# A change to a kernel

A Trainium2 kernel in Tile for eight cores. Each change is traced through the code before it is run; then its result is given, and at the end why.

## The inputs

From the reference program:

~~~python
D_MODEL = 1024
BATCH = 1
SEQ = 1024
DEPTH = 1
MEM_LEN = 256
SSM_WIDTH = D_MODEL // 2
SSM_GROUP = 16
SSM_GROUPS = SSM_WIDTH // SSM_GROUP
SSM_STATE = 64
SSM_LOG_STEP_MIN = math.log(1e-3)
SSM_LOG_STEP_MAX = math.log(1e-1)
GLA_WIDTH = D_MODEL - SSM_WIDTH
GLA_HEADS = 4
GLA_DV = GLA_WIDTH // GLA_HEADS
GLA_DK = GLA_DV // 2
GLA_KEY_WIDTH = GLA_HEADS * GLA_DK
GLA_GATE_RANK = 16
GLA_TAU = 16.0
GLA_CHUNK = 16
MIX_WIDTH = SSM_WIDTH + GLA_WIDTH
IN_COLS = SSM_WIDTH + 2 * GLA_KEY_WIDTH + 2 * GLA_WIDTH + GLA_GATE_RANK
MEM_HEADS = 4
MEM_HEAD_DIM = D_MODEL // MEM_HEADS
D_FF = 4 * D_MODEL
DN_ALPHA = (2.0 * DEPTH) ** 0.25
DN_BETA = (8.0 * DEPTH) ** -0.25
LN_EPS = 1e-5
kernel_name = "hybrid_s5_gla_memxattn_deepnorm"
~~~

## The kernel

This version passes the check below. Parts that the changes do not touch are left out, as marked.

~~~python
import math
import ml_dtypes
import numpy as np
import concourse.bass as bass
from concourse import mybir
F32 = mybir.dt.float32
BF16 = mybir.dt.bfloat16
F16 = mybir.dt.float16
U16 = mybir.dt.uint16
ACT = mybir.ActivationFunctionType
ALU = mybir.AluOpType
AX = mybir.AxisListType
ALPHA = 2.0 ** 0.25
EPS = 1e-5
GROUPS = [list(range(8))]
NM = 9 + 128
def input_shard_spec():
    every = ("core_a", "core_b", "hbm")
    grouped = {
        k: (None, every, None) for k in ("ssm_lam_re", "ssm_lam_im", "ssm_d")
    }
    grouped.update(
# ... lines 23 to 29 left out
    }
def bc(ap, axis, n):
    a = ap.unsqueeze(axis)
    shape = list(a.shape)
    shape[axis] = n
    return a.to_broadcast(shape)
def kernel(tc, ins, outs):
# ... lines 37 to 48 left out
    tt, tp = p[None, :], p[:, None]
    def between(lo, hi):
        return ((tp > lo) & (tp <= hi)).astype(np.float32)
    dm = [between(tt // 16 * 16 + 7, tt) - between(tt, tt // 16 * 16 + 7)]
# ... lines 53 to 58 left out
    mult = np.concatenate([np.arange(9), 8 * np.arange(128)]).astype(np.float32)
# ... lines 60 to 66 left out
    with ExitStack() as es:
        cst = es.enter_context(tc.sbuf_pool(name="cst", bufs=1))
        wp = es.enter_context(tc.sbuf_pool(name="wp", bufs=1))
        big = es.enter_context(tc.sbuf_pool(name="big", bufs=5))
        wk = es.enter_context(tc.sbuf_pool(name="wk", bufs=1))
        sm = es.enter_context(tc.sbuf_pool(name="sm", bufs=2))
        ps = es.enter_context(tc.psum_pool(name="ps", bufs=1))
        es_a = ExitStack()
        wa = es_a.enter_context(tc.sbuf_pool(name="wa", bufs=1))
        def bank(dtype=F32, shape=(128, 512)):
            return ps.tile(list(shape), dtype, name="bank", tag="bank", bufs=4)
        def acc1(n, shape=(128, 512)):
            return ps.tile(list(shape), F32, name="acc%d" % n, tag="acc%d" % n, bufs=1)
        def trb(dt=BF16):
            return ps.tile([128, 8, 128], dt, name="trb", tag="trb", bufs=2)
        def after(later, first, sync=False):
            tc.add_manual_dep(later.ins, first.ins.name, mybir.DependencyInfo(
                mybir.DependencyClass.Sync if sync else mybir.DependencyClass.NoSync, mybir.DependencyReason.DATA),
                reason="order")
        zero = cst.tile([128, 512], BF16, name="zero")
        mhalf = cst.tile([128, 4], F32, name="mhalf")
        ones = cst.tile([128, 128], F32, name="ones")
        Sh = wa.tile([128, 2, 2, 132], BF16, name="Sh")
# ... lines 90 to 93 left out
        dummy = cst.tile([128, 1], F32, name="dummy")
        V, G, A, PE = nc.vector, nc.gpsimd, nc.scalar, nc.tensor
        def table(func):
            A.activation(dummy[:], zero[:, 0:1], func)
        def warm(n):
            t = bank()
            for _ in range(n):
                PE.matmul(t[:], zero[:, 0:128], zero[:], start=True, stop=True)
        vecs = [("emb_ln_g", 8), ("emb_ln_b", 8), ("mem_ln_g", 8), ("mem_ln_b", 8), ("ln1_g", 8),
                ("ln1_b", 8), ("ln2_g", 8), ("ln2_b", 8), ("b_glu", 4), ("gla_norm_g", 4)]
        col, r0 = {}, 0
        prow0 = cst.tile([16, 128], BF16, name="prow0")
        prow1 = cst.tile([56, 128], BF16, name="prow1")
        pload = {}
        for n, (k, m) in enumerate(vecs):
# ... lines 109 to 114 left out
            r0 += m
        def load_vec(k, eng):
            return eng.dma_start(out=pload[k][0], in_=pload[k][1])
        x_sb = wa.tile([128, 1024], BF16, name="x_sb")
        lr_b = cst.tile([128, 2], BF16, name="lr_b")
        li_b = cst.tile([128, 2], BF16, name="li_b")
        ls_b = cst.tile([128, 4], BF16, name="ls_b")
        multb = cst.tile([128, NM], F32, name="multb")
        cb = cst.tile([128, 896], U16, name="cb")
        bb = cst.tile([128, 2, 2, 16], BF16, name="bb")
        cc0 = cst.tile([64, 2, 64], BF16, name="cc0")
        wgu = cst.tile([17, 256], BF16, name="wgu")
        dsk = cst.tile([128, 1], BF16, name="dsk")
        dmx = cst.tile([128, 6, 128], U16, name="dmx")
        dmat = dmx[:].rearrange("p a b -> p (a b)").bitcast(BF16)
        pidm = cst.tile([128, 8], F32, name="pidm")
        ident = cb[:, 0:128].bitcast(BF16)
        mk = cb[:, 128:384]
        sel = cb[:, 384:896].bitcast(BF16).rearrange("p (h a b) -> p h a b", h=2, a=2)
        st_v = "(q a) s -> (a s) q"
        A.dma_start(out=ls_b[:], in_=ins["ssm_log_step"][0:1, :].to_broadcast([128, 4]))
        A.dma_start(out=li_b[:], in_=ins["ssm_lam_im"][0].rearrange(st_v, a=2))
        A.dma_start(out=cb[:, 0:384], in_=cb_d[:, 0:384])
        A.dma_start(out=multb[:], in_=mult_d[0:1, :].to_broadcast([128, NM]))
# ... lines 139 to 142 left out
        for ri, sfx in enumerate(("re", "im")):
            G.dma_start(out=bb[:, ri], in_=ins["ssm_b_" + sfx][0].rearrange("(q a) s h -> (a s) q h", a=2))
        w_in = ins["w_in"][0].rearrange("(k p) c -> p k c", p=128)
        win_a = big.tile([128, 8, 1024], BF16, name="win_a", tag="w")
        win_u, win_qk = win_a[:, :, 0:512], win_a[:, :, 512:1024]
        win_b = big.tile([128, 8, 1024], BF16, name="win_b", tag="w")
        win_v, win_r = win_b[:, :, 0:512], win_b[:, :, 512:1024]
        win_g = wp.tile([128, 8, 16], BF16, name="win_g")
        issued = []
        def load(dst, src):
            d = nc.sync.dma_start(out=dst, in_=src)
            if len(issued) >= 4:
                tc.add_manual_dep(d.ins, issued[-4].ins.name, mybir.DependencyInfo(
                    mybir.DependencyClass.Sync, mybir.DependencyReason.DATA), reason="few loads in flight")
            issued.append(d)
        def load2(dst, src, n=4):
            w = dst.shape[1] // n
            for h in range(n):
                load(dst[:, h * w:h * w + w], src[:, h * w:h * w + w])
        load2(win_u, w_in[:, :, 0:512], 2)
        for ri, sfx in enumerate(("re", "im")):
# ... lines 164 to 173 left out
        mem_sb = wa.tile([128, 2, 1024], BF16, name="mem_sb")
        load2(mem_sb[:], ins["mem"][0].rearrange("(a p) d -> p a d", p=128), 2)
        wkv = wp.tile([128, 8, 256], BF16, name="wkv")
        load2(wkv[:], ins["w_mkv"][0].rearrange("(k p) c -> p k c", p=128), 2)
        wglu = wp.tile([128, 4, 512], BF16, name="wglu")
        load2(wglu[:], ins["w_glu"][0].rearrange("(k p) c -> p k c", p=128), 2)
        def load_big(src, name, pool=None):
            t = (pool or big).tile([128, 8, 1024], BF16, name=name, tag="w")
            load2(t, src, 8)
            return t
        kp = "(k p) c -> p k c"
        w_out = load_big(ins["w_out"][0].rearrange(kp, p=128), "w_out")
        w_mq = load_big(ins["w_mq"][0].rearrange(kp, p=128), "w_mq")
        w_mo = load_big(ins["w_mo"][0].rearrange(kp, p=128), "w_mo")
        ff1_d = ins["w_ff1"][0].rearrange(kp, p=128)
        ff2_d = ins["w_ff2"][0].rearrange(kp, p=128)
        g3 = cst.tile([128, 1024], BF16, name="g3")
        b3 = cst.tile([128, 1024], BF16, name="b3")
        def ln_norm(halves, eps, between=None, dve=False):
            st = sm.tile([128, 2, 6], F32, name="ln_st")
            for h in range(2):
                V.bn_stats(st[:, h], halves[h])
            mv = sm.tile([128, 2], F32, name="ln_mv")
            V.bn_aggr(mv[:], st[:].rearrange("p a b -> p (a b)"))
            rs = sm.tile([128, 2], F32, name="ln_rs")
            V.tensor_scalar(mv[:, 1:2], mv[:, 1:2], eps, None, ALU.add)
            G.tensor_tensor(rs[:, 0:1], mv[:, 1:2], mhalf[:, 0:1], ALU.pow)
            if between is not None:
                between()
            xh = sm.tile([128, 1024], F16, name="ln_xh")
            if not dve:
                V.tensor_scalar(rs[:, 1:2], mv[:, 0:1], rs[:, 0:1], -1.0, ALU.mult, ALU.mult)
                A.activation(xh[:, 512:1024], halves[1], ACT.Identity, bias=rs[:, 1:2], scale=rs[:, 0:1])
            for h in range(2 if dve else 1):
                V.tensor_scalar(xh[:, h * 512:h * 512 + 512], halves[h], mv[:, 0:1], rs[:, 0:1], ALU.subtract, ALU.mult)
            return xh
        def to_T(xh, g, b, name, dst=None):
            t = [trb(F16), trb(F16)]
            for k in range(8):
                PE.transpose(t[k % 2][:, k, :], xh[:, k * 128:(k + 1) * 128], idh[:])
            h = dst if dst is not None else wk.tile([128, 8, 128], F16, name=name, tag={"h2T": "yT"}.get(name, name))[:]
            for k in range(8):
                gc = pcol[:, col[g] + k:col[g] + k + 1]
                bcl = pcol[:, col[b] + k:col[b] + k + 1]
                if k % 2 == 0:
                    V.tensor_scalar(h[:, k, :], t[0][:, k, :], gc, bcl, ALU.mult, ALU.add)
                else:
                    A.activation(h[:, k, :], t[1][:, k, :], ACT.Identity, bias=bcl, scale=gc)
            return h
        uT = wk.tile([128, 8, 64], BF16, name="uT")
        kvg = wk.tile([128, 8, 512], F16, name="kvg")
        NU = 256 + 4
        stg = wk.tile([128, 8, NU], BF16, name="stg")
        gR = wk.tile([128, 8, 64], BF16, name="gR")
        NOUT = 4
        OW = 1024 // NOUT
        es1 = ExitStack()
        cc = es1.enter_context(tc.collective(replica_groups=GROUPS, sems=4,
                                             shared_outs=[uT[:], kvg[:], stg[:], gR[:]]))
        sems = cc.sems
        ms = ExitStack()
        ET = mybir.EngineType
        ms.enter_context(tc.manual_schedule(engines={ET.PE, ET.DVE, ET.Activation, ET.Pool, ET.SP}))
        glr = wa.tile([17, 128], F16, name="glr")
        G.memset(glr[:], 1.0)
        EXt = wa.tile([128, 2, 1216], BF16, name="EX")
        CXt = wa.tile([128, 2, 1216], BF16, name="CX")
        rho = wa.tile([128, 2, 2, 128], F32, name="rho")
# ... lines 242 to 244 left out
        idh = cst.tile([128, 128], F16, name="idh")
        pcol = cst.tile([128, 96], F32, name="pcol")
        def small(name, shape=(128, 2)):
            return cst.tile(list(shape), F32, name=name)
# ... lines 249 to 251 left out
        MAGIC = 1.5 * 2.0 ** 23
        C1 = 6.28125
        C2 = 2 * math.pi - 6.28125
        mg = wa.tile([128, 2, 9], F32, name="mg")
        def s5_scalars():
            V.tensor_copy(idh[:], ident)
            V.tensor_copy(lr[:], lr_b[:])
# ... lines 259 to 285 left out
        qx = wa.tile([128, 2, 2, 128], BF16, name="qx")
# ... lines 287 to 290 left out
        G.dma_start(out=pidm[:], in_=pid_d[bass.ds(pid, 1), :].to_broadcast([128, 8]))
        ang = wa.tile([128, 2, 2, NM], F32, name="ang", tag="f2", bufs=5)
        angt = wa.tile([128, 2, 2, NM], F32, name="angt", tag="f2", bufs=5)
        hT = to_T(xh, "emb_ln_g", "emb_ln_b", "hT")
# ... lines 295 to 299 left out
        sc_t = wa.tile([128, 2, 2, NM], F32, name="sc_t")
# ... lines 301 to 305 left out
        uS = wa.tile([128, 8, 64], BF16, name="uS")
# ... lines 307 to 312 left out
        cc.remote_dma_broadcast_einops(uT[:], uS[:], remote_sem=sems[0], rearrange="R p S f -> S p R f")
        cc.wait_inc(sems[0], 16, acquire=[uT[:]])
        for k in ("ln1_g", "ln1_b", "ln2_g", "ln2_b"):
            load_vec(k, G)
        G.dma_start(out=cb[:, 384:896], in_=cb_d[:, 384:896])
        A.activation(sc_t[:], ang[:], ACT.Sin, scale=6.2831845)
        pC = bank(BF16, (128, 1024))
        for ri in range(2):
# ... lines 321 to 326 left out
        Cs = wa.tile([128, 2, 2, 16], F32, name="Cs")
# ... lines 328 to 331 left out
        Cn = wa.tile([128, 2, 2, 16], F32, name="Cn")
        V.tensor_scalar(Cn[:], Cs[:], -1.0, None, ALU.mult)
        PW = wa.tile([128, 2, 2, 9], F32, name="PW")
# ... lines 335 to 346 left out
        Bd = wa.tile([128, 2, 2, 16], F32, name="Bd")
        tb = [wa.tile([128, 2, 16], F32, name="tb%d" % n) for n in range(4)]
# ... lines 349 to 356 left out
        kT = wa.tile([128, 2, 128], BF16, name="kT")
        for n in range(2):
            if n == 1:
                pG = bank(F32, (128, 512))
                PE.matmul(pG[:, 0:256], glr[:], wgu[:], start=True, stop=True)
                ga = wa.tile([128, 256], F32, name="ga")
                gk = wa.tile([128, 256], F32, name="gk")
                gkh = wa.tile([128, 2, 256], BF16, name="gkh")
# ... lines 365 to 378 left out
        EX, CX = (t[:, :, 0:1152].rearrange("p r (q k c) -> p r q k c", q=2, c=64) for t in (EXt, CXt))
        w1, w2, w3, w4 = (wa.tile([128, 2, 9, 16], F32, name="w%d" % n) for n in range(1, 5))
        def spread(V, w1, w2, dst, ri, s0, nk, a_r, a_i, x0, x1, op):
            V.tensor_tensor(w1[:, :, 0:nk], bc(a_r, 3, 16), bc(x0, 2, nk), ALU.mult)
            V.tensor_tensor(w2[:, :, 0:nk], bc(a_i, 3, 16), bc(x1, 2, nk), ALU.mult)
            for g2 in range(2):
                pr = slice(g2 * 64, g2 * 64 + 64)
                dv = dst[pr, ri].rearrange("p (q f) -> p q f", q=2)[:, :, s0 * 64:(s0 + nk) * 64]
                dv = dv.rearrange("p q (k c) -> p q k c", c=64)[:, :, :, g2 * 16:g2 * 16 + 16]
                V.tensor_tensor(dv, w1[pr, :, 0:nk], w2[pr, :, 0:nk], op)
        er, ei = PW[:, 0, :, 0:8], PW[:, 1, :, 0:8]
        dd = cst.tile([128, 2, 64], BF16, name="dd")
# ... lines 391 to 398 left out
        WX = wk.tile([128, 4, 2, 2, 128], BF16, name="WX", tag="A8")
        for b4 in range(2):
            wx_t = trb()
            for n in range(8):
                i2, ri, q = b4 * 2 + n // 4, (n // 2) % 2, n % 2
                PE.transpose(wx_t[:, n, :], EX[:, ri, q, 1 + 2 * i2:3 + 2 * i2, :].rearrange("p k c -> p (k c)"), ident)
            (V.tensor_copy if b4 else A.copy)(WX[:, b4 * 2:b4 * 2 + 2].rearrange("p a b c d -> p (a b c) d"), wx_t[:])
        spread(V, w1, w2, CXt, 0, 0, 9, PW[:, 0], PW[:, 1], Cs[:, 0], Cs[:, 1], ALU.subtract)
        pv = bank()
        for k in range(8):
            PE.matmul(pv[:], hT[:, k, :], win_v[:, k, :], start=(k == 0), stop=(k == 7))
        v = wa.tile([128, 4, 128], BF16, name="v")
        A.copy(v[:].rearrange("p a b -> p (a b)"), pv[:])
        E = wa.tile([128, 7, 2, 128], BF16, name="E")
        stS = wk.tile([128, NU], BF16, name="stS")
        pB = bank(F32, (128, 2, 2, 128))
        for hp in range(2):
            for n in range(2):
                PE.matmul(pB[:, hp].rearrange("p a b -> p (a b)"), gkh[:, n, hp * 128:hp * 128 + 128], dmat[:, 512:768],
                          start=(n == 0), stop=(n == 1))
        A.activation(E[:, 5:7].rearrange("p a h b -> p h a b"), pB[:], ACT.Exp)
        Fq = wa.tile([128, 5, 2, 2, 128], BF16, name="Fq")
        Fk = wa.tile([128, 5, 2, 128], BF16, name="Fk")
        for hp in range(2):
            pD = bank(F32, (128, 4, 128))
            for n in range(2):
                PE.matmul(pD[:].rearrange("p a b -> p (a b)"), gkh[:, n, hp * 128:hp * 128 + 128], dmat[:, 0:512],
                          start=(n == 0), stop=(n == 1))
            A.activation(E[:, 0, hp], pD[:, 0], ACT.Exp)
            A.activation(E[:, 1, hp], pD[:, 0], ACT.Exp, scale=-1.0)
            A.activation(E[:, 2:5, hp], pD[:, 1:4], ACT.Exp)
        V.tensor_copy(stS[:, 256:258], pB[:, :, 0, 127])
        V.tensor_tensor(Fk[:, 4], kT[:], E[:, 6], ALU.mult)
        V.tensor_tensor(stS[:, 258:260], pB[:, :, 0, 127], stS[:, 256:258], ALU.subtract)
        tk = trb()
        for hp in range(2):
            PE.transpose(tk[:, hp, :], Fk[:, 4, hp, :], ident)
        khat = wa.tile([128, 2, 128], BF16, name="khat")
        V.tensor_copy(khat[:], tk[:, 0:2, :])
        pU = bank(F32, (128, 2, 128))
        for h in range(4):
            hq, o = h // 2, (h % 2) * 64
            PE.matmul(pU[o:o + 64, hq, :], khat[:, hq, o:o + 64], v[:, h, :], start=True, stop=True)
        A.copy(stS[:, 0:256].rearrange("p (a b) -> p a b", a=2), pU[:])
        cc.remote_dma_broadcast_einops(stg[:], stS[:], remote_sem=sems[1], repeat="R p f -> S p R f")
        cc.wait_inc(sems[1], 16, acquire=[stg[:]])
        G.memset(Fq[:, 3].bitcast(F32), 0.0)
        G.memset(Fk[:, 3].bitcast(F32), 0.0)
        sc = wa.tile([128, 4, 128], BF16, name="sc")
        G.memset(sc[:], 0.0)
        V.tensor_tensor(Fq[:, 0], qx[:], bc(E[:, 0], 2, 2), ALU.mult)
        V.tensor_tensor(Fk[:, 0], kT[:], E[:, 1], ALU.mult)
        uj = uT[:].rearrange("p r (c i) -> p i (r c)", i=4)
        pX = bank(F32, (128, 2, 2, 128))
        for q in range(2):
            for ri in range(2):
                for i2 in range(4):
                    PE.matmul(pX[:, q, ri, :], WX[:, i2, ri, q, :], uj[:, 3 - i2, :], start=(i2 == 0), stop=(i2 == 3))
        pr_ = bank()
        for k in range(8):
            PE.matmul(pr_[:], hT[:, k, :], win_r[:, k, :], start=(k == 0), stop=(k == 7))
        r_sb = wa.tile([128, 512], F32, name="r_sb", tag="x_sb")
        A.copy(r_sb[:], pr_[:])
        ff1.append(load_big(ff1_d[:, :, 1024:2048], "ff1_1"))
        pt = bank(BF16, (128, 1024))
        PE.transpose(pt[:, 0:56], prow1[:], ident[0:56, 0:56])
        pK = bank(F32, (128, 4, 2, 64))
        for dl in range(4):
            for par in range(2):
# ... lines 468 to 471 left out
                if dl == 0:
                    PE.matmul(pK[:, 0, par, :], ident, dd[:, par], start=False, stop=True)
        KD = wa.tile([128, 4, 128], BF16, name="KD")
        A.copy(KD[:].rearrange("p a b -> p (a b)"), pK[:].rearrange("p a b c -> p (a b c)"))
        p0 = bank(F32, (128, 4, 128))
        for hp in range(2):
            hs = slice(2 * hp, 2 * hp + 2)
            PE.matmul(p0[:, hs, :], Fk[:, 0, hp, :], Fq[:, 0, hp], start=True, stop=True)
        py = acc1(1, (128, 4, 128))
        for dl in range(4):
            PE.matmul(py[:, dl:4, :], KD[:, dl, :], uj[:, 0:4 - dl, :], start=(dl == 0), stop=False,
                      skip_group_check=True)
        cosT = sc_t[:, 1, :, 9:NM]
        sinT = sc_t[:, 0, :, 9:NM]
        z1 = wa.tile([128, 2, 2, 128], F32, name="z1", tag="f2", bufs=5)
        z2 = wa.tile([128, 2, 2, 128], F32, name="z2", tag="f2", bufs=5)
        Z = wa.tile([128, 2, 2, 128], F32, name="Z", tag="f2", bufs=5)
        Sg = wa.tile([128, 2, 2, 128], F32, name="Sg", tag="f2", bufs=5)
        fl = "p a b c -> p (a b c)"
        V.tensor_tensor(z1[:], pX[:], bc(cosT, 2, 2), ALU.mult)
        V.tensor_tensor(z2[:], pX[:], bc(sinT, 2, 2), ALU.mult)
        V.tensor_tensor(Z[:, :, 0], z1[:, :, 0], z2[:, :, 1], ALU.add)
        V.tensor_tensor(Z[:, :, 1], z1[:, :, 1], z2[:, :, 0], ALU.subtract)
        V.tensor_tensor_scan(Sg[:].rearrange(fl), rho[:].rearrange(fl), Z[:].rearrange(fl), 0.0, ALU.mult, ALU.add)
        V.tensor_tensor(Fq[:, 4], qx[:], bc(E[:, 5], 2, 2), ALU.mult)
        V.tensor_tensor(z1[:], Sg[:], bc(cosT, 2, 2), ALU.mult)
        V.tensor_tensor(z2[:], Sg[:], bc(sinT, 2, 2), ALU.mult)
        Bl_all = wk.tile([128, 2, 8], F32, name="Bl_all")
        Bcum = wk.tile([128, 2, 8], F32, name="Bcum")
        V.tensor_tensor(Bl_all[:], stg[:, :, 256:258].rearrange("p r a -> p a r"),
                        stg[:, :, 258:260].rearrange("p r a -> p a r"), ALU.add)
        V.tensor_tensor(Bl_all[:], Bl_all[:], bc(pidm[:], 1, 2), ALU.mult)
        for hp in range(2):
# ... lines 505 to 507 left out
        table(ACT.Gelu_apprx_tanh)
        V.tensor_tensor(Sh[:, :, 0, 4:132], z1[:, :, 0], z2[:, :, 1], ALU.subtract)
        V.tensor_tensor(Sh[:, :, 1, 4:132], z1[:, :, 1], z2[:, :, 0], ALU.add)
        V.tensor_copy(pcol[:, 32:88], pt[:, 0:56])
        for n, s in enumerate((64, 32, 16)):
            cv = "p a (c t) -> p a c t"
            for hp in range(2):
                qv = Fq[:, 1 + n, hp].rearrange(cv, t=2 * s)[:, :, :, s:2 * s]
                xv = qx[:, hp].rearrange(cv, t=2 * s)[:, :, :, s:2 * s]
                ev = bc(E[:, 2 + n, hp].rearrange("p (c t) -> p c t", t=2 * s)[:, :, s:2 * s], 1, 2)
                G.tensor_tensor(qv, xv, ev, ALU.mult)
            def left(t):
                return t.rearrange(cv, t=2 * s)[:, :, :, 0:s]
            G.tensor_tensor(left(Fk[:, 1 + n]), left(kT[:]), left(E[:, 2 + n]), ALU.mult)
        for m in range(4):
            for n in range(4):
                ri, q = n // 2, n % 2
                PE.matmul(py[:, m, :], CX[:, ri, q, 2 * m + 1:2 * m + 3, :].rearrange("p k c -> p (k c)"),
                          Sh[:, q, ri, 3:131], start=False, stop=(n == 3), skip_group_check=True)
        gS = wa.tile([128, 8, 64], BF16, name="gS")
        A.activation(gS[:].rearrange("p s (c j) -> p j (s c)", j=4), py[:], ACT.Gelu_apprx_tanh)
        cc.remote_dma_broadcast_einops(gR[:], gS[:], remote_sem=sems[2], rearrange="R p S f -> S p R f")
        cc.wait_inc(sems[2], 16, acquire=[gR[:]])
        p1 = bank(F32, (128, 4, 128))
        PE.matmul(p1[:].rearrange("p a b -> p (a b)"), zero[:, 0:128], Fq[:, 0].rearrange("p a b c -> p (a b c)"),
                  start=True, stop=False, skip_group_check=True)
        for hp in range(2):
            hs = slice(2 * hp, 2 * hp + 2)
            PE.matmul(p1[0:64, hs, 64:128], Fk[:, 1, hp, 0:64], Fq[:, 1, hp, :, 64:128], start=False, stop=True,
                      skip_group_check=True)
        for hp in range(2):
# ... lines 539 to 543 left out
            for c in range(4):
                a = 32 * c
                PE.matmul(p1[a:a + 32, hs, a:a + 32], Fk[:, 3, hp, a:a + 32], Fq[:, 3, hp, :, a:a + 32],
                          start=False, stop=True, skip_group_check=True)
        V.copy_predicated(sc[:], bc(mk[:, 0:128], 1, 4), p0[:])
        V.tensor_tensor(Bcum[:], Bcum[:], bc(pidm[:], 1, 2), ALU.mult)
        qs = wk.tile([128, 7, 2, 2, 128], BF16, name="qs", tag="A8")
        for hp in range(2):
            for b in range(7):
                if b == 6:
                    A.activation(qs[:, b, hp], Fq[:, 4, hp], ACT.Copy, scale=Bcum[:, hp, b:b + 1])
                else:
                    V.tensor_scalar(qs[:, b, hp], Fq[:, 4, hp], Bcum[:, hp, b:b + 1], None, ALU.mult)
        V.copy_predicated(sc[:], bc(mk[:, 128:256], 1, 4), p1[:])
        table(ACT.Sigmoid)
        rt = wa.tile([128, 512], F32, name="rt", tag="f2", bufs=5)
        A.activation(rt[:], r_sb[:], ACT.Sigmoid)
        sr = wa.tile([128, 4, 128], F32, name="sr", tag="f2", bufs=5)
        po = acc1(0, (128, 4, 128))
        for h in range(4):
            hp = h // 2
            for b in range(7):
                PE.matmul(po[:, h, :], qs[:, b, hp, h % 2], stg[:, b, hp * 128:(hp + 1) * 128],
                          start=(b == 0), stop=False)
            PE.matmul(po[:, h, :], sc[:, h, :], v[:, h, :], start=False, stop=True)
        warm(3)
        mst = [sm.tile([128, 2, 6], F32, name="ln_st") for _ in range(2)]
        mmv = [sm.tile([128, 2], F32, name="ln_mv") for _ in range(2)]
        mrs = [sm.tile([128, 2], F32, name="ln_rs") for _ in range(2)]
        mxh = [sm.tile([128, 1024], F16, name="ln_xh") for _ in range(2)]
        V.tensor_tensor(sr[:].rearrange("p a b -> p (a b)"), rt[:], r_sb[:], ALU.mult)
        ssq = sm.tile([128, 4], F32, name="ssq")
        rso = sm.tile([128, 4], F32, name="rso")
        junk = wa.tile([128, 128], F32, name="junk")
        for h in range(4):
            A.activation(junk[:], po[:, h, :], ACT.Square, accum_out=ssq[:, h:h + 1])
        for a in range(2):
            for h in range(2):
                V.bn_stats(mst[a][:, h], mem_sb[:, a, h * 512:h * 512 + 512])
            V.bn_aggr(mmv[a][:], mst[a][:].rearrange("p a b -> p (a b)"))
            V.tensor_scalar(mmv[a][:, 1:2], mmv[a][:, 1:2], EPS, None, ALU.add)
            G.tensor_tensor(mrs[a][:, 0:1], mmv[a][:, 1:2], mhalf[:, 0:1], ALU.pow)
            if a == 0:
                V.tensor_scalar(rso[:], ssq[:], 1.0 / 128, EPS, ALU.mult, ALU.add)
                G.tensor_tensor(rso[:], rso[:], mhalf[:], ALU.pow)
        def mem_norm(a):
            for h in range(2):
                V.tensor_scalar(mxh[a][:, h * 512:h * 512 + 512], mem_sb[:, a, h * 512:h * 512 + 512], mmv[a][:, 0:1],
                                mrs[a][:, 0:1], ALU.subtract, ALU.mult)
        gn = cst.tile([128, 4], F32, name="gn")
        V.tensor_scalar(gn[:], pcol[:, col["gla_norm_g"]:col["gla_norm_g"] + 4], 1.0 / ALPHA, None, ALU.mult)
        pgt = bank(F32, (128, 4, 128))
        for m in range(4):
            dst = pgt[:, m, :].rearrange("p (t a) -> p a t", a=2)
            for jh in range(2):
                for par in range(2):
                    PE.matmul(dst[:, jh], sel[:, jh, par, :], gR[:, 2 * m + par, :], start=(par == 0), stop=(par == 1))
        gT = wa.tile([128, 4, 128], BF16, name="gT", tag="gkh")
        gth = wa.tile([128, 4, 128], F32, name="gth", tag="f2", bufs=5)
        yT = wk.tile([128, 8, 128], F16, name="yT")
        V.tensor_copy(gT[:], pgt[:])
        mem_norm(0)
        o2 = wa.tile([128, 4, 128], BF16, name="o2", tag="gk")
        for h in range(4):
            V.scalar_tensor_tensor(o2[:, h, :], po[:, h, :], rso[:, h:h + 1], sr[:, h, :], ALU.mult, ALU.mult)
        pgl = bank(F32, (128, 4, 128))
        for m in range(4):
# ... lines 611 to 617 left out
        for m in range(4):
            A.activation(gth[:, m, :], pgl[:, m, :], ACT.Sigmoid, bias=pcol[:, col["b_glu"] + m:col["b_glu"] + m + 1])
        V.scalar_tensor_tensor(yT[:, 0:4], gth[:], 1.0 / ALPHA, pgt[:], ALU.mult, ALU.mult)
        table(ACT.Exp)
        mT = wk.tile([128, 8, 256], F16, name="mT", tag="mT")
        to_T(mxh[0], "mem_ln_g", "mem_ln_b", None, dst=mT[:, :, 0:128])
        mem_norm(1)
        def project(actT, w_of, nk, resT, ks=None, late=4):
            ks = list(ks or range(nk))
            a = [acc1(hf) for hf in range(2)]
            for hf in range(2):
                for r in range(4):
                    PE.matmul(a[hf][:, r * 128:r * 128 + 128], resT[:, hf * 4 + r, :], ident, start=(r == 0),
                              stop=False, skip_group_check=True)
            order = [(k, hf) for k in ks[:-late] for hf in range(2)]
            order += [(k, hf) for hf in range(2) for k in ks[-late:]]
            for k, hf in order:
                PE.matmul(a[hf][:], actT[:, k, :], w_of(k)[:, hf * 512:hf * 512 + 512], start=False,
                          stop=(k == ks[-1]), skip_group_check=True)
            return [a[0][:], a[1][:]]
        es_a.close()
        big2 = es.enter_context(tc.sbuf_pool(name="big2", bufs=3, reuse_waits="tile"))
        for a in (2, 3):
            ff1.append(load_big(ff1_d[:, :, a * 1024:(a + 1) * 1024], "ff1_%d" % a, big2))
        ff2 = [load_big(ff2_d[:, a * 8:(a + 1) * 8, :], "ff2_%d" % a, big2 if a == 0 else None) for a in range(4)]
        load(g3[:], ins["ln3_g"][0:1].to_broadcast([128, 1024]))
        load(b3[:], ins["ln3_b"][0:1].to_broadcast([128, 1024]))
        y1 = project(yT, lambda k: w_out[:, k, :], 8, hT, ks=[4, 5, 6, 7, 0, 1, 2, 3])
        to_T(mxh[1], "mem_ln_g", "mem_ln_b", None, dst=mT[:, :, 128:256])
        kvS = wk.tile([128, 512], F16, name="kvS")
        def mem_kv():
            pkv = bank(F32, (128, 2, 256))
            for m in range(2):
                for k in range(8):
                    PE.matmul(pkv[:, m, :], wkv[:, k, m * 128:(m + 1) * 128], mT[:, k, :], start=(k == 0), stop=(k == 7))
            A.copy(kvS[:], pkv[:].rearrange("p a b -> p (a b)"))
            cc.remote_dma_broadcast_einops(kvg[:], kvS[:], remote_sem=sems[3], repeat="R p f -> S p R f")
            cc.wait_inc(sems[3], 16, acquire=[kvg[:]])
        xh1 = ln_norm(y1, EPS / ALPHA ** 2, between=mem_kv)
        h1T = to_T(xh1, "ln1_g", "ln1_b", "h1T")
        mqT = wk.tile([128, 8, 128], F16, name="mqT")
        pT = wk.tile([128, 4, 2, 128], F16, name="pT")
        oT = wk.tile([128, 8, 128], F16, name="oT", tag="hT")
        vm = wk.tile([128, 2, 1024], F16, name="vm", tag="mT")
        isc = 256.0 ** -0.5
        pqs, pss, pes = [], [], []
        def mq(g):
            pq = bank(F32, (128, 4, 128))
            for k in range(8):
                for m in range(4):
                    c0 = (g * 4 + m) * 128
                    PE.matmul(pq[:, m, :], w_mq[:, k, c0:c0 + 128], h1T[:, k, :], start=(k == 0 and m == 0),
                              stop=(k == 7 and m == 3), skip_group_check=True)
            (V.tensor_copy if g else A.copy)(mqT[:, 4 * g:4 * g + 4], pq[:])
        def scores(g):
            t = bank(F32, (128, 2, 256))
            for h2 in range(2):
                h = g * 2 + h2
                for m in range(2):
                    PE.matmul(t[:, h2, :], mqT[:, 2 * h + m, :], kvg[:, h, m * 256:(m + 1) * 256],
                              start=(m == 0), stop=(m == 1))
            mx = sm.tile([128, 2], F32, name="mx")
            V.tensor_reduce(mx[:], t[:], AX.X, ALU.max)
            V.tensor_scalar(mx[:], mx[:], -isc, None, ALU.mult)
            pe = sm.tile([128, 2, 256], F16, name="pe")
            sums = sm.tile([128, 2], F32, name="sums")
            for h2 in range(2):
                A.activation(pe[:, h2], t[:, h2], ACT.Exp, bias=mx[:, h2:h2 + 1], scale=isc,
                             accum_out=sums[:, h2:h2 + 1])
            return pe, sums
        def probs(g, pe, sums):
            V.reciprocal(sums[:], sums[:])
            for h2 in range(2):
                V.tensor_scalar(pe[:, h2], pe[:, h2], sums[:, h2:h2 + 1], None, ALU.mult)
            t = trb(F16)
            for n in range(4):
                PE.transpose(t[:, n, :], pe[:, n // 2, (n % 2) * 128:(n % 2) * 128 + 128], idh[:])
            V.tensor_copy(pT[:, 2 * g:2 * g + 2].rearrange("p a b c -> p (a b) c"), t[:, 0:4])
        def av(g):
            pov = bank(F32, (128, 4, 128))
            for n in range(4):
                h, m = 2 * g + n // 2, n % 2
                for mt in range(2):
                    c0 = h * 256 + m * 128
                    PE.matmul(pov[:, n, :], vm[:, mt, c0:c0 + 128], pT[:, h, mt, :], start=(mt == 0), stop=(mt == 1))
            A.activation(oT[:, 4 * g:4 * g + 4], pov[:], ACT.Copy, scale=1.0 / ALPHA)
        mq(0)
        mq(1)
        s0 = scores(0)
        for mt in range(2):
            t = trb(F16)
            for n in range(8):
                r, m = 4 + n // 2, n % 2
                PE.transpose(t[:, n, :], kvg[:, r, m * 256 + mt * 128:m * 256 + mt * 128 + 128], idh[:])
            (V.tensor_copy if mt else A.copy)(vm[:, mt], t[:].rearrange("p a b -> p (a b)"))
        s1 = scores(1)
        warm(6)
        probs(0, *s0)
        probs(1, *s1)
        av(0)
        av(1)
        y2 = project(oT, lambda k: w_mo[:, k, :], 8, h1T)
        warm(10)
        h2T = to_T(ln_norm(y2, EPS / ALPHA ** 2), "ln2_g", "ln2_b", "h2T")
        hid = wk.tile([128, 32, 128], BF16, name="hid", tag="A8")
        for g in range(8):
# ... lines 724 to 729 left out
            rl = sm.tile([128, 4, 128], BF16, name="rl")
# ... lines 731 to 735 left out
        ogt = big.tile([128, NOUT, 8, OW], BF16, name="ogt", tag="w")
        with tc.collective(replica_groups=GROUPS, sems=NOUT, shared_outs=[ogt[:]]) as cc2:
            xh3 = ln_norm(y3, EPS / ALPHA ** 2)
            for n in range(NOUT):
                cs = slice(n * OW, (n + 1) * OW)
                fo = sm.tile([128, OW], BF16, name="fo")
                V.tensor_tensor(fo[:], xh3[:, cs], g3[:, cs], ALU.mult)
                V.tensor_tensor(fo[:], fo[:], b3[:, cs], ALU.add)
                cc2.remote_dma_broadcast_einops(ogt[:, n], fo[:], remote_sem=cc2.sems[n], repeat="R p f -> S p R f")
                cc2.wait_inc(cc2.sems[n], 16, acquire=[ogt[:, n]])
                nc.sync.dma_start(out=out[0].rearrange("(r p) f -> p r f", r=8)[:, :, cs], in_=ogt[:, n])
~~~

## The check

Each version is built for the chip and then run in the instruction-level simulator with its race detector on. The run must end, and the outputs must be finite and agree with the reference within bounds. A version can fail by a data race, a semaphore race, a deadlock, NaN or inf, wrong values, a read of memory that it has not written, or a refusal by the build. The simulator fills memory that was never written with NaN and refuses most reads of bytes that still belong to an earlier tile. Tile gives a tile its slot at its first write; tiles of one tag take their slots in the order in which the code first writes them, while other ready work may be reordered; a deadlock over slots is found when the kernel is built.

## Change 1, to the kernel above

~~~diff
--- before.py
+++ after.py
@@ -96,6 +96,8 @@
         def table(func):
             A.activation(dummy[:], zero[:, 0:1], func)
         def warm(n):
+            if not n:
+                return
             t = bank()
             for _ in range(n):
                 PE.matmul(t[:], zero[:, 0:128], zero[:], start=True, stop=True)
@@ -181,6 +183,10 @@
             t = (pool or big).tile([128, 8, 1024], BF16, name=name, tag="w")
             load2(t, src, 8)
             return t
+        g3r = cst.tile([1, 1024], BF16, name="g3r")
+        b3r = cst.tile([1, 1024], BF16, name="b3r")
+        nc.sync.dma_start(out=g3r[:], in_=ins["ln3_g"][0:1])
+        nc.sync.dma_start(out=b3r[:], in_=ins["ln3_b"][0:1])
         kp = "(k p) c -> p k c"
         w_out = load_big(ins["w_out"][0].rearrange(kp, p=128), "w_out")
         w_mq = load_big(ins["w_mq"][0].rearrange(kp, p=128), "w_mq")
@@ -404,11 +410,6 @@
                 PE.transpose(wx_t[:, n, :], EX[:, ri, q, 1 + 2 * i2:3 + 2 * i2, :].rearrange("p k c -> p (k c)"), ident)
             (V.tensor_copy if b4 else A.copy)(WX[:, b4 * 2:b4 * 2 + 2].rearrange("p a b c d -> p (a b c) d"), wx_t[:])
         spread(V, w1, w2, CXt, 0, 0, 9, PW[:, 0], PW[:, 1], Cs[:, 0], Cs[:, 1], ALU.subtract)
-        pv = bank()
-        for k in range(8):
-            PE.matmul(pv[:], hT[:, k, :], win_v[:, k, :], start=(k == 0), stop=(k == 7))
-        v = wa.tile([128, 4, 128], BF16, name="v")
-        A.copy(v[:].rearrange("p a b -> p (a b)"), pv[:])
         E = wa.tile([128, 7, 2, 128], BF16, name="E")
         stS = wk.tile([128, NU], BF16, name="stS")
         pB = bank(F32, (128, 2, 2, 128))
@@ -417,19 +418,35 @@
                 PE.matmul(pB[:, hp].rearrange("p a b -> p (a b)"), gkh[:, n, hp * 128:hp * 128 + 128], dmat[:, 512:768],
                           start=(n == 0), stop=(n == 1))
         A.activation(E[:, 5:7].rearrange("p a h b -> p h a b"), pB[:], ACT.Exp)
+        uj = uT[:].rearrange("p r (c i) -> p i (r c)", i=4)
+        pX = bank(F32, (128, 2, 2, 128))
+        for q in range(2):
+            for ri in range(2):
+                for i2 in range(4):
+                    PE.matmul(pX[:, q, ri, :], WX[:, i2, ri, q, :], uj[:, 3 - i2, :], start=(i2 == 0), stop=(i2 == 3))
         Fq = wa.tile([128, 5, 2, 2, 128], BF16, name="Fq")
         Fk = wa.tile([128, 5, 2, 128], BF16, name="Fk")
-        for hp in range(2):
-            pD = bank(F32, (128, 4, 128))
-            for n in range(2):
-                PE.matmul(pD[:].rearrange("p a b -> p (a b)"), gkh[:, n, hp * 128:hp * 128 + 128], dmat[:, 0:512],
-                          start=(n == 0), stop=(n == 1))
-            A.activation(E[:, 0, hp], pD[:, 0], ACT.Exp)
-            A.activation(E[:, 1, hp], pD[:, 0], ACT.Exp, scale=-1.0)
-            A.activation(E[:, 2:5, hp], pD[:, 1:4], ACT.Exp)
+        G.memset(Fq[:, 3].bitcast(F32), 0.0)
+        G.memset(Fk[:, 3].bitcast(F32), 0.0)
+        sc = wa.tile([128, 4, 128], BF16, name="sc")
+        G.memset(sc[:], 0.0)
+        pv = bank()
+        for k in range(8):
+            PE.matmul(pv[:], hT[:, k, :], win_v[:, k, :], start=(k == 0), stop=(k == 7))
+        v = wa.tile([128, 4, 128], BF16, name="v")
+        A.copy(v[:].rearrange("p a b -> p (a b)"), pv[:])
         V.tensor_copy(stS[:, 256:258], pB[:, :, 0, 127])
         V.tensor_tensor(Fk[:, 4], kT[:], E[:, 6], ALU.mult)
         V.tensor_tensor(stS[:, 258:260], pB[:, :, 0, 127], stS[:, 256:258], ALU.subtract)
+        cosT = sc_t[:, 1, :, 9:NM]
+        sinT = sc_t[:, 0, :, 9:NM]
+        z1 = wa.tile([128, 2, 2, 128], F32, name="z1", tag="f2", bufs=5)
+        z2 = wa.tile([128, 2, 2, 128], F32, name="z2", tag="f2", bufs=5)
+        Z = wa.tile([128, 2, 2, 128], F32, name="Z", tag="f2", bufs=5)
+        Sg = wa.tile([128, 2, 2, 128], F32, name="Sg", tag="f2", bufs=5)
+        fl = "p a b c -> p (a b c)"
+        V.tensor_tensor(z1[:], pX[:], bc(cosT, 2, 2), ALU.mult)
+        V.tensor_tensor(z2[:], pX[:], bc(sinT, 2, 2), ALU.mult)
         tk = trb()
         for hp in range(2):
             PE.transpose(tk[:, hp, :], Fk[:, 4, hp, :], ident)
@@ -442,18 +459,14 @@
         A.copy(stS[:, 0:256].rearrange("p (a b) -> p a b", a=2), pU[:])
         cc.remote_dma_broadcast_einops(stg[:], stS[:], remote_sem=sems[1], repeat="R p f -> S p R f")
         cc.wait_inc(sems[1], 16, acquire=[stg[:]])
-        G.memset(Fq[:, 3].bitcast(F32), 0.0)
-        G.memset(Fk[:, 3].bitcast(F32), 0.0)
-        sc = wa.tile([128, 4, 128], BF16, name="sc")
-        G.memset(sc[:], 0.0)
-        V.tensor_tensor(Fq[:, 0], qx[:], bc(E[:, 0], 2, 2), ALU.mult)
-        V.tensor_tensor(Fk[:, 0], kT[:], E[:, 1], ALU.mult)
-        uj = uT[:].rearrange("p r (c i) -> p i (r c)", i=4)
-        pX = bank(F32, (128, 2, 2, 128))
-        for q in range(2):
-            for ri in range(2):
-                for i2 in range(4):
-                    PE.matmul(pX[:, q, ri, :], WX[:, i2, ri, q, :], uj[:, 3 - i2, :], start=(i2 == 0), stop=(i2 == 3))
+        for hp in range(2):
+            pD = bank(F32, (128, 4, 128))
+            for n in range(2):
+                PE.matmul(pD[:].rearrange("p a b -> p (a b)"), gkh[:, n, hp * 128:hp * 128 + 128], dmat[:, 0:512],
+                          start=(n == 0), stop=(n == 1))
+            A.activation(E[:, 0, hp], pD[:, 0], ACT.Exp)
+            A.activation(E[:, 1, hp], pD[:, 0], ACT.Exp, scale=-1.0)
+            A.activation(E[:, 2:5, hp], pD[:, 1:4], ACT.Exp)
         pr_ = bank()
         for k in range(8):
             PE.matmul(pr_[:], hT[:, k, :], win_r[:, k, :], start=(k == 0), stop=(k == 7))
@@ -462,6 +475,19 @@
         ff1.append(load_big(ff1_d[:, :, 1024:2048], "ff1_1"))
         pt = bank(BF16, (128, 1024))
         PE.transpose(pt[:, 0:56], prow1[:], ident[0:56, 0:56])
+        for n, s in enumerate((64, 32, 16)):
+            cv = "p a (c t) -> p a c t"
+            for hp in range(2):
+                qv = Fq[:, 1 + n, hp].rearrange(cv, t=2 * s)[:, :, :, s:2 * s]
+                xv = qx[:, hp].rearrange(cv, t=2 * s)[:, :, :, s:2 * s]
+                ev = bc(E[:, 2 + n, hp].rearrange("p (c t) -> p c t", t=2 * s)[:, :, s:2 * s], 1, 2)
+                G.tensor_tensor(qv, xv, ev, ALU.mult)
+            def left(t):
+                return t.rearrange(cv, t=2 * s)[:, :, :, 0:s]
+            G.tensor_tensor(left(Fk[:, 1 + n]), left(kT[:]), left(E[:, 2 + n]), ALU.mult)
+        V.tensor_tensor(Z[:, :, 0], z1[:, :, 0], z2[:, :, 1], ALU.add)
+        V.tensor_tensor(Z[:, :, 1], z1[:, :, 1], z2[:, :, 0], ALU.subtract)
+        V.tensor_tensor_scan(Sg[:].rearrange(fl), rho[:].rearrange(fl), Z[:].rearrange(fl), 0.0, ALU.mult, ALU.add)
         pK = bank(F32, (128, 4, 2, 64))
         for dl in range(4):
             for par in range(2):
@@ -473,6 +499,8 @@
                     PE.matmul(pK[:, 0, par, :], ident, dd[:, par], start=False, stop=True)
         KD = wa.tile([128, 4, 128], BF16, name="KD")
         A.copy(KD[:].rearrange("p a b -> p (a b)"), pK[:].rearrange("p a b c -> p (a b c)"))
+        V.tensor_tensor(Fq[:, 0], qx[:], bc(E[:, 0], 2, 2), ALU.mult)
+        V.tensor_tensor(Fk[:, 0], kT[:], E[:, 1], ALU.mult)
         p0 = bank(F32, (128, 4, 128))
         for hp in range(2):
             hs = slice(2 * hp, 2 * hp + 2)
@@ -481,21 +509,16 @@
         for dl in range(4):
             PE.matmul(py[:, dl:4, :], KD[:, dl, :], uj[:, 0:4 - dl, :], start=(dl == 0), stop=False,
                       skip_group_check=True)
-        cosT = sc_t[:, 1, :, 9:NM]
-        sinT = sc_t[:, 0, :, 9:NM]
-        z1 = wa.tile([128, 2, 2, 128], F32, name="z1", tag="f2", bufs=5)
-        z2 = wa.tile([128, 2, 2, 128], F32, name="z2", tag="f2", bufs=5)
-        Z = wa.tile([128, 2, 2, 128], F32, name="Z", tag="f2", bufs=5)
-        Sg = wa.tile([128, 2, 2, 128], F32, name="Sg", tag="f2", bufs=5)
-        fl = "p a b c -> p (a b c)"
-        V.tensor_tensor(z1[:], pX[:], bc(cosT, 2, 2), ALU.mult)
-        V.tensor_tensor(z2[:], pX[:], bc(sinT, 2, 2), ALU.mult)
-        V.tensor_tensor(Z[:, :, 0], z1[:, :, 0], z2[:, :, 1], ALU.add)
-        V.tensor_tensor(Z[:, :, 1], z1[:, :, 1], z2[:, :, 0], ALU.subtract)
-        V.tensor_tensor_scan(Sg[:].rearrange(fl), rho[:].rearrange(fl), Z[:].rearrange(fl), 0.0, ALU.mult, ALU.add)
         V.tensor_tensor(Fq[:, 4], qx[:], bc(E[:, 5], 2, 2), ALU.mult)
         V.tensor_tensor(z1[:], Sg[:], bc(cosT, 2, 2), ALU.mult)
         V.tensor_tensor(z2[:], Sg[:], bc(sinT, 2, 2), ALU.mult)
+        msum = wk.tile([128, 2, 2], F32, name="msum")
+        mmv = wk.tile([128, 2, 2], F32, name="mmv")
+        mrs = wk.tile([128, 2], F32, name="mrs")
+        mxh = [sm.tile([128, 1024], F16, name="ln_xh") for _ in range(2)]
+        for a in range(2):
+            A.activation(mxh[a][:], mem_sb[:, a], ACT.Copy, accum_out=msum[:, 0, a:a + 1])
+            A.activation(mxh[a][:], mem_sb[:, a], ACT.Square, accum_out=msum[:, 1, a:a + 1])
         Bl_all = wk.tile([128, 2, 8], F32, name="Bl_all")
         Bcum = wk.tile([128, 2, 8], F32, name="Bcum")
         V.tensor_tensor(Bl_all[:], stg[:, :, 256:258].rearrange("p r a -> p a r"),
@@ -509,25 +532,6 @@
         V.tensor_tensor(Sh[:, :, 0, 4:132], z1[:, :, 0], z2[:, :, 1], ALU.subtract)
         V.tensor_tensor(Sh[:, :, 1, 4:132], z1[:, :, 1], z2[:, :, 0], ALU.add)
         V.tensor_copy(pcol[:, 32:88], pt[:, 0:56])
-        for n, s in enumerate((64, 32, 16)):
-            cv = "p a (c t) -> p a c t"
-            for hp in range(2):
-                qv = Fq[:, 1 + n, hp].rearrange(cv, t=2 * s)[:, :, :, s:2 * s]
-                xv = qx[:, hp].rearrange(cv, t=2 * s)[:, :, :, s:2 * s]
-                ev = bc(E[:, 2 + n, hp].rearrange("p (c t) -> p c t", t=2 * s)[:, :, s:2 * s], 1, 2)
-                G.tensor_tensor(qv, xv, ev, ALU.mult)
-            def left(t):
-                return t.rearrange(cv, t=2 * s)[:, :, :, 0:s]
-            G.tensor_tensor(left(Fk[:, 1 + n]), left(kT[:]), left(E[:, 2 + n]), ALU.mult)
-        for m in range(4):
-            for n in range(4):
-                ri, q = n // 2, n % 2
-                PE.matmul(py[:, m, :], CX[:, ri, q, 2 * m + 1:2 * m + 3, :].rearrange("p k c -> p (k c)"),
-                          Sh[:, q, ri, 3:131], start=False, stop=(n == 3), skip_group_check=True)
-        gS = wa.tile([128, 8, 64], BF16, name="gS")
-        A.activation(gS[:].rearrange("p s (c j) -> p j (s c)", j=4), py[:], ACT.Gelu_apprx_tanh)
-        cc.remote_dma_broadcast_einops(gR[:], gS[:], remote_sem=sems[2], rearrange="R p S f -> S p R f")
-        cc.wait_inc(sems[2], 16, acquire=[gR[:]])
         p1 = bank(F32, (128, 4, 128))
         PE.matmul(p1[:].rearrange("p a b -> p (a b)"), zero[:, 0:128], Fq[:, 0].rearrange("p a b c -> p (a b c)"),
                   start=True, stop=False, skip_group_check=True)
@@ -545,16 +549,31 @@
                 a = 32 * c
                 PE.matmul(p1[a:a + 32, hs, a:a + 32], Fk[:, 3, hp, a:a + 32], Fq[:, 3, hp, :, a:a + 32],
                           start=False, stop=True, skip_group_check=True)
+        for m in range(4):
+            for n in range(4):
+                ri, q = n // 2, n % 2
+                PE.matmul(py[:, m, :], CX[:, ri, q, 2 * m + 1:2 * m + 3, :].rearrange("p k c -> p (k c)"),
+                          Sh[:, q, ri, 3:131], start=False, stop=(n == 3), skip_group_check=True)
+        gS = wa.tile([128, 8, 64], BF16, name="gS")
+        A.activation(gS[:].rearrange("p s (c j) -> p j (s c)", j=4), py[:], ACT.Gelu_apprx_tanh)
+        cc.remote_dma_broadcast_einops(gR[:], gS[:], remote_sem=sems[2], rearrange="R p S f -> S p R f")
+        cc.wait_inc(sems[2], 16, acquire=[gR[:]])
         V.copy_predicated(sc[:], bc(mk[:, 0:128], 1, 4), p0[:])
+        V.copy_predicated(sc[:], bc(mk[:, 128:256], 1, 4), p1[:])
         V.tensor_tensor(Bcum[:], Bcum[:], bc(pidm[:], 1, 2), ALU.mult)
         qs = wk.tile([128, 7, 2, 2, 128], BF16, name="qs", tag="A8")
+        V.tensor_scalar(mmv[:], msum[:], 1.0 / 1024, None, ALU.mult)
+        V.tensor_tensor(mrs[:], mmv[:, 0], mmv[:, 0], ALU.mult)
+        V.tensor_tensor(mmv[:, 1], mmv[:, 1], mrs[:], ALU.subtract)
+        V.tensor_scalar(mmv[:, 1], mmv[:, 1], 0.0, EPS, ALU.max, ALU.add)
+        G.tensor_tensor(mrs[:], mmv[:, 1], mhalf[:, 0:2], ALU.pow)
+        G.tensor_scalar(mxh[0][:], mem_sb[:, 0], mmv[:, 0, 0:1], mrs[:, 0:1], ALU.subtract, ALU.mult)
         for hp in range(2):
             for b in range(7):
                 if b == 6:
                     A.activation(qs[:, b, hp], Fq[:, 4, hp], ACT.Copy, scale=Bcum[:, hp, b:b + 1])
                 else:
                     V.tensor_scalar(qs[:, b, hp], Fq[:, 4, hp], Bcum[:, hp, b:b + 1], None, ALU.mult)
-        V.copy_predicated(sc[:], bc(mk[:, 128:256], 1, 4), p1[:])
         table(ACT.Sigmoid)
         rt = wa.tile([128, 512], F32, name="rt", tag="f2", bufs=5)
         A.activation(rt[:], r_sb[:], ACT.Sigmoid)
@@ -567,31 +586,6 @@
                           start=(b == 0), stop=False)
             PE.matmul(po[:, h, :], sc[:, h, :], v[:, h, :], start=False, stop=True)
         warm(3)
-        mst = [sm.tile([128, 2, 6], F32, name="ln_st") for _ in range(2)]
-        mmv = [sm.tile([128, 2], F32, name="ln_mv") for _ in range(2)]
-        mrs = [sm.tile([128, 2], F32, name="ln_rs") for _ in range(2)]
-        mxh = [sm.tile([128, 1024], F16, name="ln_xh") for _ in range(2)]
-        V.tensor_tensor(sr[:].rearrange("p a b -> p (a b)"), rt[:], r_sb[:], ALU.mult)
-        ssq = sm.tile([128, 4], F32, name="ssq")
-        rso = sm.tile([128, 4], F32, name="rso")
-        junk = wa.tile([128, 128], F32, name="junk")
-        for h in range(4):
-            A.activation(junk[:], po[:, h, :], ACT.Square, accum_out=ssq[:, h:h + 1])
-        for a in range(2):
-            for h in range(2):
-                V.bn_stats(mst[a][:, h], mem_sb[:, a, h * 512:h * 512 + 512])
-            V.bn_aggr(mmv[a][:], mst[a][:].rearrange("p a b -> p (a b)"))
-            V.tensor_scalar(mmv[a][:, 1:2], mmv[a][:, 1:2], EPS, None, ALU.add)
-            G.tensor_tensor(mrs[a][:, 0:1], mmv[a][:, 1:2], mhalf[:, 0:1], ALU.pow)
-            if a == 0:
-                V.tensor_scalar(rso[:], ssq[:], 1.0 / 128, EPS, ALU.mult, ALU.add)
-                G.tensor_tensor(rso[:], rso[:], mhalf[:], ALU.pow)
-        def mem_norm(a):
-            for h in range(2):
-                V.tensor_scalar(mxh[a][:, h * 512:h * 512 + 512], mem_sb[:, a, h * 512:h * 512 + 512], mmv[a][:, 0:1],
-                                mrs[a][:, 0:1], ALU.subtract, ALU.mult)
-        gn = cst.tile([128, 4], F32, name="gn")
-        V.tensor_scalar(gn[:], pcol[:, col["gla_norm_g"]:col["gla_norm_g"] + 4], 1.0 / ALPHA, None, ALU.mult)
         pgt = bank(F32, (128, 4, 128))
         for m in range(4):
             dst = pgt[:, m, :].rearrange("p (t a) -> p a t", a=2)
@@ -602,7 +596,20 @@
         gth = wa.tile([128, 4, 128], F32, name="gth", tag="f2", bufs=5)
         yT = wk.tile([128, 8, 128], F16, name="yT")
         V.tensor_copy(gT[:], pgt[:])
-        mem_norm(0)
+        V.tensor_tensor(sr[:].rearrange("p a b -> p (a b)"), rt[:], r_sb[:], ALU.mult)
+        ssq = sm.tile([128, 4], F32, name="ssq")
+        rso = sm.tile([128, 4], F32, name="rso")
+        junk = wa.tile([128, 128], F32, name="junk")
+        for h in range(4):
+            A.activation(junk[:], po[:, h, :], ACT.Square, accum_out=ssq[:, h:h + 1])
+        V.tensor_scalar(rso[:], ssq[:], 1.0 / 128, EPS, ALU.mult, ALU.add)
+        G.tensor_tensor(rso[:], rso[:], mhalf[:], ALU.pow)
+        mT = wk.tile([128, 8, 256], F16, name="mT", tag="mT")
+        to_T(mxh[0], "mem_ln_g", "mem_ln_b", None, dst=mT[:, :, 0:128])
+        nb1 = wk.tile([128, 1], F32, name="nb1")
+        V.tensor_scalar(nb1[:], mmv[:, 0, 1:2], mrs[:, 1:2], -1.0, ALU.mult, ALU.mult)
+        gn = cst.tile([128, 4], F32, name="gn")
+        V.tensor_scalar(gn[:], pcol[:, col["gla_norm_g"]:col["gla_norm_g"] + 4], 1.0 / ALPHA, None, ALU.mult)
         o2 = wa.tile([128, 4, 128], BF16, name="o2", tag="gk")
         for h in range(4):
             V.scalar_tensor_tensor(o2[:, h, :], po[:, h, :], rso[:, h:h + 1], sr[:, h, :], ALU.mult, ALU.mult)
@@ -618,13 +625,12 @@
         for m in range(4):
             A.activation(gth[:, m, :], pgl[:, m, :], ACT.Sigmoid, bias=pcol[:, col["b_glu"] + m:col["b_glu"] + m + 1])
         V.scalar_tensor_tensor(yT[:, 0:4], gth[:], 1.0 / ALPHA, pgt[:], ALU.mult, ALU.mult)
+        A.activation(mxh[1][:], mem_sb[:, 1], ACT.Identity, bias=nb1[:], scale=mrs[:, 1:2])
         table(ACT.Exp)
-        mT = wk.tile([128, 8, 256], F16, name="mT", tag="mT")
-        to_T(mxh[0], "mem_ln_g", "mem_ln_b", None, dst=mT[:, :, 0:128])
-        mem_norm(1)
-        def project(actT, w_of, nk, resT, ks=None, late=4):
+        def project(actT, w_of, nk, resT, ks=None, late=4, hold=0):
             ks = list(ks or range(nk))
             a = [acc1(hf) for hf in range(2)]
+            warm(hold)
             for hf in range(2):
                 for r in range(4):
                     PE.matmul(a[hf][:, r * 128:r * 128 + 128], resT[:, hf * 4 + r, :], ident, start=(r == 0),
@@ -640,9 +646,7 @@
         for a in (2, 3):
             ff1.append(load_big(ff1_d[:, :, a * 1024:(a + 1) * 1024], "ff1_%d" % a, big2))
         ff2 = [load_big(ff2_d[:, a * 8:(a + 1) * 8, :], "ff2_%d" % a, big2 if a == 0 else None) for a in range(4)]
-        load(g3[:], ins["ln3_g"][0:1].to_broadcast([128, 1024]))
-        load(b3[:], ins["ln3_b"][0:1].to_broadcast([128, 1024]))
-        y1 = project(yT, lambda k: w_out[:, k, :], 8, hT, ks=[4, 5, 6, 7, 0, 1, 2, 3])
+        y1 = project(yT, lambda k: w_out[:, k, :], 8, hT, ks=[4, 5, 6, 7, 0, 1, 2, 3], hold=6)
         to_T(mxh[1], "mem_ln_g", "mem_ln_b", None, dst=mT[:, :, 128:256])
         kvS = wk.tile([128, 512], F16, name="kvS")
         def mem_kv():
@@ -689,7 +693,7 @@
             V.reciprocal(sums[:], sums[:])
             for h2 in range(2):
                 V.tensor_scalar(pe[:, h2], pe[:, h2], sums[:, h2:h2 + 1], None, ALU.mult)
-            t = trb(F16)
+            t = bank(F16, (128, 4, 128))
             for n in range(4):
                 PE.transpose(t[:, n, :], pe[:, n // 2, (n % 2) * 128:(n % 2) * 128 + 128], idh[:])
             V.tensor_copy(pT[:, 2 * g:2 * g + 2].rearrange("p a b c -> p (a b) c"), t[:, 0:4])
@@ -704,18 +708,25 @@
         mq(0)
         mq(1)
         s0 = scores(0)
+        s1 = scores(1)
         for mt in range(2):
             t = trb(F16)
             for n in range(8):
                 r, m = 4 + n // 2, n % 2
                 PE.transpose(t[:, n, :], kvg[:, r, m * 256 + mt * 128:m * 256 + mt * 128 + 128], idh[:])
             (V.tensor_copy if mt else A.copy)(vm[:, mt], t[:].rearrange("p a b -> p (a b)"))
-        s1 = scores(1)
         warm(6)
         probs(0, *s0)
         probs(1, *s1)
         av(0)
         av(1)
+        onesb = cst.tile([1, 128], BF16, name="onesb")
+        V.memset(onesb[:], 1.0)
+        for dst, src in ((g3, g3r), (b3, b3r)):
+            for hf in range(2):
+                t = bank()
+                PE.matmul(t[:], onesb[:], src[:, hf * 512:hf * 512 + 512], start=True, stop=True)
+                (V.tensor_copy if hf else A.copy)(dst[:, hf * 512:hf * 512 + 512], t[:])
         y2 = project(oT, lambda k: w_mo[:, k, :], 8, h1T)
         warm(10)
         h2T = to_T(ln_norm(y2, EPS / ALPHA ** 2), "ln2_g", "ln2_b", "h2T")
~~~

### Trace

**1. The diff, hunk by hunk.**
- `warm`: returns when n is 0.
- `g3r`, `b3r`: new `cst` tiles [1,1024] BF16, two sync DMAs.
- `pv`/`v` move after `pX`; `pX`, `uj`, the memsets and `z1`, `z2` move ahead of `tk`; the `pD` loop moves after the `stg` send.
- Pool's `Fq`/`Fk` 1..3 products, `Z` and the scan move before `pK`; `Fq[:, 0]`, `Fk[:, 0]` after `KD`.
- Memory statistics become `msum`, `mmv`, `mrs` in `wk`; `mxh` is written early by ScalarE.
- `p1` goes ahead of the `CX` matmuls; both `copy_predicated` stand together.
- `mxh[0]` is normalised on Pool, `mxh[1]` on ScalarE through `nb1`; `to_T(mxh[0])` moves up.
- `project` gains `hold`; the broadcast loads of `g3`, `b3` go.
- `probs` uses a `bank`; `s1` precedes `vm`; `onesb` and four matmuls fill `g3`, `b3`.

**2. Do the four "bank" slots still turn over?** First writes run pB, pX, pv, pU, pD0, pD1, pr_, pt, pK, p0, p1, pgt. The four tiles ahead of pD0 are pB, pX, pv, pU. pD0 needs one back: pB's last reader is `V.tensor_tensor(stS[:, 258:260], ...)`, which precedes z1, needs only pB and `stS`, and is not behind pD. pD1 can take pX after `z2`, or pv after `A.copy(v...)`. pr_ and pt then follow the copies of v and pU; pK follows pD0's exponentials. pt stays until `V.tensor_copy(pcol[:, 32:88], pt[:, 0:56])`, p0 until its mask copy, leaving two slots for pK and p1. No circular wait is found.

**3. Does V wait on a PE instruction queued behind something V must do?** V reaches z1 when pX is done; pX needs WX (written above) and `uT`, whose send and `cc.wait_inc(sems[0], 16, acquire=[uT[:]])` stand far earlier. PE then does pv and tk; tk needs `Fk[:, 4]`, queued on V before z1. khat follows z2. Nothing cycles. Later, p0 needs `Fq[:, 0]`, after the scan on V; the scan needs only pX data, `sc_t` and rho. The order closes.

**4. Do the moved Pool products meet their inputs?** `G.memset(Fq[:, 3]...)` now precedes the stg send, and `G.tensor_tensor(qv, xv, ev, ALU.mult)` for n=2 writes half of `Fq[:, 3]` afterwards. `E[:, 2:5, hp]` is written in the pD loop above. `p1` reads them after that; its zero-weight start matmul reads `Fq[:, 0]`, written before p0. Lines 539 to 543 are not printed. The masks keep their order: p0 then p1.

**5. Does interleaving p1 between two parts of `py` clear its accumulation?** The Trainium skill's PSUM page says a first-matmul flag clears bits only in the bank of its own output. py is in `acc1`, p1 in `bank`, so different banks; py's dl=0 matmul covers all four columns blocks and the rest accumulate. No loss.

**6. Tag "f2".** z1, z2, Z, Sg are followed by rt, sr, gth: five slots. sr can take z1's or z2's slot, both last read in `Sh`, long before. Earlier holders ang and angt are read by the Sin that makes `sc_t`, which z1 itself needs. Other users of the tag may be in unprinted lines.

**7. Statistics.** For a=0, Copy then Square write `mxh[0]` with sums into `msum[:, 0, 0:1]` and `msum[:, 1, 0:1]`; a=1 the next column. All four are filled before `V.tensor_scalar(mmv[:], msum[:], 1.0 / 1024, ...)`. Mean square minus squared mean, clamped at 0, plus EPS, to −0.5: correct. `nb1` is −mean·rstd, which with `scale=mrs[:, 1:2]` gives (x−mean)·rstd. Pool reads only SBUF. The two "ln_xh" slots: the earlier `xh` was read by `to_T` for hT; `xh1` comes after `to_T(mxh[0])`. pcol columns of mem_ln are filled from pt before. `mem_sb` is last read before `es_a.close()`.

**8. Attention and g3.** Banks: pq0, pq1, s0, s1 fill four; mqT copies release pq0 and pq1, warm takes one, probs the next. `mx`, `pe`, `sums` have two buffers each and two are open. The K=1 matmul takes `onesb` [1,128] and `src` [1,512], out [128,512]: one bank of F32. `V.memset(onesb[:], 1.0)` and the two DMAs write them first. g3 and b3 are complete before the tail reads them.

**9. Is there room in SBUF?** Growth per partition: g3r 2048, b3r 2048, onesb 256, and four 32-byte tiles (msum, mmv, mrs, nb1): 4480 bytes. One-partition tiles still reserve their bytes on every partition. Total of the printed tiles before the change, in bytes:
- `cst`: zero 1024, ones 512, prow 512, multb 576, cb 1792, bb 128, cc0 256, wgu 512, dmx 1536, g3 and b3 4096, idh 256, pcol 384, dd 256, eight small tiles 256: 12096.
- `wp`: 256 + 4096 + 4096 = 8448. `big`: 5 × 16384 = 81920.
- `wk`: uT 1024, kvg 8192, stg 4160, gR 1024, hT 2048, h1T 2048, yT 2048, A8 8192, stS 544, Bl_all and Bcum 128, mT 4096, kvS 1024, mqT 2048, pT 2048: 38624.
- `sm`: (2048 + 1024 + 1024 + 512 + 256 of small ones) × 2 = 9728.
- `wa`: Sh 1056, x_sb 2048, mem_sb 4096, glr 256, EX and CX 9728, rho 2048, mg 96, qx 1024, f2 10960, sc_t 2192, uS 1024, Cs, Cn, PW, Bd 928, tb 512, kT 512, ga, gk, gkh 3072, w1 to w4 4608, v 1024, E 3584, Fq 5120, Fk 2560, khat 512, sc 1024, KD 1024, gS 1024, junk 512: 60544.

The sum is 211360. The SBUF page gives 224 KiB less 16 KiB of descriptor scratch, about 208 KiB, or 212992. Before: 1632 bytes left, for the unprinted small tiles. After: 215840, over by 2848.

**10. Does anything shrink or leave?** `mst` and the former `mmv`, `mrs` used tags ln_st, ln_mv, ln_rs, which `ln_norm` still uses, so removing them frees nothing. `wa` closes only after every `wa` tile above was in use, and `big2` (49152) fits in its place; that does not help the first phase. `cst` and `wk` are opened below `wa`, so their late tiles count beside it if pools are sized whole. Nothing printed compensates for the 4480 bytes.

**11. Weighing.** Ordering, banks and arithmetic all close. The remaining finding is space: printed tiles alone exceed about 208 KiB by 2848 bytes, on every schedule, and at build time. The doubt is whether the limit is exactly that and pools are sized by whole tags. The forecast is a build refusal for lack of space; should it fit, the riskiest new access is Pool's write of `mxh[0]` over ScalarE's Square output, ordered through `mrs`, which depends on `msum`.

Verdict before the run: the build refuses it (chance of passing: 40 in 100).

### Result

The version was refused by the build.

~~~text
ValueError: Not enough space for pool "wa" with 59.21875 kb per partition, max_allocated=0 in MemoryType.SB. There was 55.75 kb per partition left
Pool allocated at kernel.py:91
~~~

## Why change 1 failed

Another version passed the same check. Against the failing version:

~~~diff
--- before.py
+++ after.py
@@ -183,10 +183,6 @@
             t = (pool or big).tile([128, 8, 1024], BF16, name=name, tag="w")
             load2(t, src, 8)
             return t
-        g3r = cst.tile([1, 1024], BF16, name="g3r")
-        b3r = cst.tile([1, 1024], BF16, name="b3r")
-        nc.sync.dma_start(out=g3r[:], in_=ins["ln3_g"][0:1])
-        nc.sync.dma_start(out=b3r[:], in_=ins["ln3_b"][0:1])
         kp = "(k p) c -> p k c"
         w_out = load_big(ins["w_out"][0].rearrange(kp, p=128), "w_out")
         w_mq = load_big(ins["w_mq"][0].rearrange(kp, p=128), "w_mq")
@@ -195,6 +191,8 @@
         ff2_d = ins["w_ff2"][0].rearrange(kp, p=128)
         g3 = cst.tile([128, 1024], BF16, name="g3")
         b3 = cst.tile([128, 1024], BF16, name="b3")
+        nc.sync.dma_start(out=g3[0:1, :], in_=ins["ln3_g"][0:1])
+        nc.sync.dma_start(out=b3[0:1, :], in_=ins["ln3_b"][0:1])
         def ln_norm(halves, eps, between=None, dve=False):
             st = sm.tile([128, 2, 6], F32, name="ln_st")
             for h in range(2):
@@ -722,10 +720,10 @@
         av(1)
         onesb = cst.tile([1, 128], BF16, name="onesb")
         V.memset(onesb[:], 1.0)
-        for dst, src in ((g3, g3r), (b3, b3r)):
+        for dst, src in ((g3, g3), (b3, b3)):
             for hf in range(2):
                 t = bank()
-                PE.matmul(t[:], onesb[:], src[:, hf * 512:hf * 512 + 512], start=True, stop=True)
+                PE.matmul(t[:], onesb[:], src[0:1, hf * 512:hf * 512 + 512], start=True, stop=True)
                 (V.tensor_copy if hf else A.copy)(dst[:, hf * 512:hf * 512 + 512], t[:])
         y2 = project(oT, lambda k: w_mo[:, k, :], 8, h1T)
         warm(10)
~~~

The message gives the pool `wa` 59.21875 kb (60640 bytes) per partition against 55.75 kb (57088) left: 3552 bytes short.

Change 1 adds no `wa` tile. The growth is in the pools counted beside it. `g3r` and `b3r`, declared `cst.tile([1, 1024], BF16, ...)`, take 2048 bytes each, because a one-partition tile still reserves its bytes on all 128. `onesb` takes 256, and `msum`, `mmv`, `mrs`, `nb1` 32 each after padding, 128 together. That is 4480. No tag loses its last user, since `ln_norm` keeps "ln_st", "ln_mv" and "ln_rs". The passing kernel was protected by 4480 − 3552 = 928 spare bytes.

The repair drops `g3r` and `b3r` and loads `g3[0:1, :]` and `b3[0:1, :]` instead. That returns 4096 bytes, so 61184 are left for 60640, with 544 to spare. It is a cure: each half of row 0 is read by its matmul before the copy overwrites that half, and the row gets its own values times 1.0.

The deciding rule, that all pools open together must fit one partition's budget, is in the message; the padding and the reservation on all partitions come from the language's own rules.

On a chip. The build refuses this version, so no program exists and nothing reaches a chip.

The trace in hindsight. The forecast was right; step 9 decided it. Step 9 is false at "f2 10960" and "sc_t 2192": padded to 32 bytes they are 11040 and 2208, so "60544" is 60640, exactly the message's figure. Hence "211360" is 211456, "215840" is 215936, and "over by 2848", which step 11 repeats, is 2944 from printed tiles; the message says 3552. "1632 bytes left" is 1536 from printed tiles; the message implies 928.

Step 6 is false at "ang and angt are read by the Sin": the printed `A.activation(sc_t[:], ang[:], ACT.Sin, ...)` reads only `ang`. Step 2's list is incomplete at "p1, pgt": `warm(3)` takes a "bank" tile through `t = bank()` and first writes it between those two.

The result settles step 11's doubt that whole pools are charged together. Most of the 608 bytes between 3552 and 2944 would fit unprinted tiles; the limit is only about 208 KiB. Steps 4, 6 and 7 leaned partly on left-out lines.

To carry over. When a change adds staging tiles to a kernel whose SBUF is nearly full, sum every pool open together with each tile padded to 32 bytes, and charge a one-partition tile its whole row length.
